# A change to a kernel

A Trainium2 kernel in Tile for eight cores. Each change is traced through the code before it is run; then its result is given, and at the end why.

## The inputs

From the reference program:

~~~python
D_MODEL = 4096
BATCH = 1
SEQ = 256
DEPTH = 1
MEM_LEN = 256
MIX_WIDTH = D_MODEL
DIFF_WIDTH = MIX_WIDTH // 2
FOURIER_WIDTH = MIX_WIDTH // 4
MEM_WIDTH = MIX_WIDTH - DIFF_WIDTH - FOURIER_WIDTH
DIFF_HEAD_DIM = 128
DIFF_HEADS = DIFF_WIDTH // (2 * DIFF_HEAD_DIM)
DIFF_V_DIM = 2 * DIFF_HEAD_DIM
FOURIER_GROUPS = 4
FOURIER_GROUP_DIM = FOURIER_WIDTH // FOURIER_GROUPS
MEM_HEADS = 4
MEM_HEAD_DIM = MEM_WIDTH // MEM_HEADS
Q_BLOCK = 128
RMS_EPS = 1e-6
LAMBDA_STD = 0.1
SPLIT_WIDTHS = (DIFF_WIDTH, DIFF_WIDTH, DIFF_WIDTH, DIFF_WIDTH,
                FOURIER_WIDTH, FOURIER_WIDTH,
                MEM_WIDTH, MEM_WIDTH)
IN_COLS = 4 * DIFF_WIDTH + 2 * FOURIER_WIDTH + 2 * MEM_WIDTH
kernel_name = 'hybrid_diffattn_fnet_memxattn_encoder'
_drawn_inputs = setup_float32
def setup_float32(seed: int = 0) -> dict:
    key = jax.random.key(0)
    ks = jax.random.split(key, 16)
    f32 = jnp.float32
    x = jax.random.normal(ks[0], (BATCH, SEQ, D_MODEL), f32)
    mem = jax.random.normal(ks[1], (BATCH, MEM_LEN, D_MODEL), f32)
    g_in = 1.0 + 0.02 * jax.random.normal(ks[2], (DEPTH, D_MODEL), f32)
    w_in = jax.random.normal(ks[3], (DEPTH, D_MODEL, IN_COLS), f32) * D_MODEL ** -0.5
    g_mem = 1.0 + 0.02 * jax.random.normal(ks[4], (DEPTH, D_MODEL), f32)
    w_mem_k = jax.random.normal(ks[5], (DEPTH, D_MODEL, MEM_WIDTH), f32) * D_MODEL ** -0.5
    w_mem_v = jax.random.normal(ks[6], (DEPTH, D_MODEL, MEM_WIDTH), f32) * D_MODEL ** -0.5
    lam_q1 = LAMBDA_STD * jax.random.normal(ks[7], (DEPTH, DIFF_HEAD_DIM), f32)
    lam_k1 = LAMBDA_STD * jax.random.normal(ks[8], (DEPTH, DIFF_HEAD_DIM), f32)
    lam_q2 = LAMBDA_STD * jax.random.normal(ks[9], (DEPTH, DIFF_HEAD_DIM), f32)
    lam_k2 = LAMBDA_STD * jax.random.normal(ks[10], (DEPTH, DIFF_HEAD_DIM), f32)
    g_subln = 1.0 + 0.02 * jax.random.normal(ks[11], (DEPTH, DIFF_V_DIM), f32)
    w_fourier = jax.random.normal(ks[12], (DEPTH, FOURIER_WIDTH, FOURIER_WIDTH), f32) * FOURIER_WIDTH ** -0.5
    w_out = jax.random.normal(ks[13], (DEPTH, MIX_WIDTH, D_MODEL), f32) * MIX_WIDTH ** -0.5
    g_final = 1.0 + 0.02 * jax.random.normal(ks[14], (D_MODEL,), f32)
    return {'x': x, 'mem': mem, 'g_in': g_in, 'w_in': w_in, 'g_mem': g_mem, 'w_mem_k': w_mem_k,
            'w_mem_v': w_mem_v, 'lam_q1': lam_q1, 'lam_k1': lam_k1, 'lam_q2': lam_q2, 'lam_k2': lam_k2,
            'g_subln': g_subln, 'w_fourier': w_fourier, 'w_out': w_out, 'g_final': g_final}
def setup_float32(seed=0):
    import zlib
    import numpy as np
    out = dict(_drawn_inputs(seed))
    spreads = {}
    factors = {'g_in': 4.2,
     'g_mem': 8.0,
     'lam_k1': 45.6,
     'lam_q2': 5.559,
     'lam_k2': 3.766,
     'g_subln': 30.589,
     'g_final': 7.747,
     'lam_q1': 3.979}
    for name, (base, spread) in spreads.items():
        noise = np.random.default_rng([zlib.crc32(name.encode()), seed]).standard_normal(out[name].shape)
        drawn = base * np.exp(spread * noise) if base else spread * noise
        out[name] = __import__('jax').numpy.asarray(drawn.astype(out[name].dtype))
    for name, factor in factors.items():
        out[name] = (out[name] * factor).astype(out[name].dtype)
    return out
def setup_inputs():
    return {k: jnp.asarray(v).astype(jnp.bfloat16) for k, v in setup_float32(0).items()}
~~~

## The kernel

This version passes the check below. Lines that stand in the diff are not repeated here, as marked.

~~~python
import numpy as np
import concourse.bass as bass
import concourse.tile as tile
from concourse import mybir
from concourse.kernels.custom_comms.mesh import tile_mesh_allgather_device
F32 = mybir.dt.float32
BF = mybir.dt.bfloat16
AF = mybir.ActivationFunctionType
ALU = mybir.AluOpType
AX = mybir.AxisListType
GROUPS = [list(range(8))]
D = 4096
S = 256
EPS = 1e-6
# ... lines 15 to 20 stand in the diff
        "w_out": (None, None, SHARD8),
    }
def kernel(tc, ins, outs):
    import ml_dtypes
    nc = tc.nc
    bf = ml_dtypes.bfloat16
    x, mem = ins["x"][0], ins["mem"][0]
    w_in = ins["w_in"][0]
    out = outs[0][0]
    def const(arr, name):
# ... lines 31 to 40 stand in the diff
    c_dist = const(dist.reshape(2, 128, 256).transpose(1, 0, 2).astype(bf), "c_dist")
# ... lines 42 to 125 stand in the diff
                    in_=ins["w_out"][0][q * 2048 + i * 1024 : q * 2048 + (i + 1) * 1024, :].rearrange("(c p) n -> p c n", p=128),
                )
        ones_f = cst.tile([128, 128], F32, name="ones_f")
        nc.vector.memset(ones_f[:], 1.0)
        ones_b = cst.tile([128, 128], BF, name="ones_b")
        nc.vector.memset(ones_b[:], 1.0)
        epst = cst.tile([128, 1], F32, name="epst")
# ... lines 133 to 216 stand in the diff
        nc.vector.tensor_reduce(ls[:], lp[:], axis=AX.X, op=ALU.add)
        le = cst.tile([128, 2], F32, name="le")
        nc.scalar.activation(le[:], ls[:], AF.Exp)
        lam = cst.tile([128, 4], F32, name="lam")
        nc.vector.scalar_tensor_tensor(lam[:, 0:1], le[:, 0:1], 0.2, le[:, 1:2], ALU.add, ALU.subtract)
        nc.vector.tensor_scalar(lam[:, 2:3], lam[:, 0:1], -1.0, None, ALU.mult)
        nc.vector.tensor_tensor(lam[:, 1:2], lam[:, 0:1], lam[:, 2:3], ALU.max)
        nc.vector.tensor_scalar(lam[:, 1:2], lam[:, 1:2], 1.0, None, ALU.add)
        nc.vector.reciprocal(lam[:, 1:2], lam[:, 1:2])
        nc.vector.tensor_tensor(lam[:, 2:3], lam[:, 2:3], lam[:, 1:2], ALU.mult)
# ... lines 227 to 241 stand in the diff
            e = wk.tile([128, 2, 256], F32, name="e", tag="e")
            sm = wk.tile([128, 2], F32, name="sm", tag="sm")
            for c in range(2):
                nc.scalar.activation(e[:, c, :], sc[:, c, :], AF.Exp, bias=mx[:, c : c + 1], accum_out=sm[:, c : c + 1])
            nc.vector.reciprocal(sm[:], sm[:])
            nc.vector.tensor_tensor(sm[:], sm[:], lam[:, 1:3], ALU.mult)
# ... lines 248 to 256 stand in the diff
                mm(oT[:, eh, :], v_sb[:, kh, eh * 128 : eh * 128 + 128], w_T[:, kh, :], eh == 0 and kh == 0, kh == 1)
        sq = cst.tile([128, 2, 256], BF, name="sq")
        nc.scalar.activation(sq[:], oT[:], AF.Square)
# ... lines 260 to 352 stand in the diff
            sm = wk.tile([128, 1], F32, name="msm", tag="sm")
            nc.scalar.activation(e[:], sp[:], AF.Exp, bias=mx[:], accum_out=sm[:])
# ... lines 355 to 393 stand in the diff
            tot = wk.tile([128, 1], F32, name="tot", tag="tot")
# ... lines 395 to 401 stand in the diff
~~~

## The check

Each version is built for the chip and then run in the instruction-level simulator with its race detector on. The run must end, and the outputs must be finite and agree with the reference within bounds. A version can fail by a data race, a semaphore race, a deadlock, NaN or inf, wrong values, a read of memory that it has not written, or a refusal by the build. The simulator fills memory that was never written with NaN and refuses most reads of bytes that still belong to an earlier tile. Tile gives a tile its slot at its first write; tiles of one tag take their slots in the order in which the code first writes them, while other ready work may be reordered; a deadlock over slots is found when the kernel is built.

## Change 1, to the kernel above

~~~diff
--- before.py
+++ after.py
@@ -15,6 +15,9 @@
 SHARD8 = ("core_a", "core_b", "hbm")
 def input_shard_spec():
     return {
+        "mem": (None, None, SHARD8),
+        "g_mem": (None, SHARD8),
+        "g_final": (SHARD8,),
         "w_mem_k": (None, None, SHARD8),
         "w_mem_v": (None, None, SHARD8),
         "w_fourier": (None, None, SHARD8),
@@ -31,10 +34,7 @@
         return nc.inline_tensor(np.ascontiguousarray(arr), name=name)
     t = np.arange(256)
     ang = 2 * np.pi * np.outer(t, t) / 256.0
-    C, Sn = np.cos(ang) / 16.0, np.sin(ang) / 16.0
-    dfts = np.concatenate([C[:, :129], Sn[:, 1:128]], axis=1)
-    c_dfts = const(dfts.reshape(2, 128, 256).transpose(1, 0, 2).astype(bf), "c_dfts")
-    fd = np.stack([0.5 * C, -0.5 * Sn], 0).reshape(2, 2, 128, 256).transpose(2, 0, 1, 3)
+    fd = np.stack([np.cos(ang), -np.sin(ang)], 0).reshape(2, 2, 128, 256).transpose(2, 0, 1, 3) / 16.0
     c_fd = const(fd.astype(bf), "c_fd")
     c_ident = const(np.eye(128).astype(bf), "c_ident")
     dist = np.abs(t[:, None] - t[None, :]).astype(np.float32)
@@ -42,84 +42,99 @@
     c_mask = const((np.arange(128)[:, None] % 32 == np.arange(32)[None, :]).astype(np.float32), "c_mask")
     slopes = np.array([2.0 ** (-8.0 * (h + 1) / 8) for h in range(8)], np.float32)
     c_slope = const(np.repeat(-slopes[:, None], 128, axis=1), "c_slope")
-    pid_sp = nc.sync.partition_id()
-    pid_pool = nc.gpsimd.partition_id()
     with (
         tc.tile_pool(name="cst", bufs=1) as cst,
         tc.tile_pool(name="big", bufs=1) as big,
         tc.tile_pool(name="wk", bufs=2) as wk,
         tc.tile_pool(name="ps", bufs=1, space=bass.MemoryType.PSUM) as ps,
     ):
-        raw = [big.tile([128, 8, 256], BF, name=f"xraw{q}", tag=f"raw{q}") for q in range(4)]
-        def load_raw(dst, src, q, engs):
-            v = src.rearrange("(T t) c -> t T c", t=32)
-            for b in range(4):
-                engs[b].dma_start(
-                    out=dst[32 * b : 32 * b + 32, :, :],
-                    in_=v[:, :, q * 1024 + b * 256 : q * 1024 + b * 256 + 256],
-                )
+        xflat = big.tile([128, 8320], BF, name="xflat", tag="xm")
+        xraw = xflat[:, 0:8192].rearrange("p (q T c) -> p q T c", q=4, T=8)
+        xv = x.rearrange("(T t) c -> t T c", t=32)
+        def load_x(q, b, eng):
+            eng.dma_start(
+                out=xraw[32 * b : 32 * b + 32, q], in_=xv[:, :, q * 1024 + b * 256 : q * 1024 + b * 256 + 256]
+            )
+        SEG = {"uz": 8192, "q": 0, "k": 2048, "v": 4096, "qz": 10240, "zd": 6144}
+        ORDER = ("uz", "q", "k", "v")
+        w1 = [big.tile([128, 4, 8, 256], BF, name=f"w1_{q}", tag=f"w1_{q}") for q in range(4)]
+        wq = [big.tile([128, 2, 8, 256], BF, name=f"wq_{q}", tag=f"wq_{q}") for q in range(4)]
+        W = {}
+        for q in range(4):
+            for i, s in enumerate(ORDER):
+                W[s, q] = w1[q][:, i]
+            W["qz", q] = wq[q][:, 0]
+            W["zd", q] = wq[q][:, 1]
+        for b in (0, 1):
+            load_x(0, b, nc.sync)
+        pid_sp = nc.sync.partition_id()
+        def load_w(s, q, j0=0, j1=8):
+            nc.sync.dma_start(
+                out=W[s, q][:, j0:j1, :],
+                in_=w_in[q * 1024 : (q + 1) * 1024, bass.ds(pid_sp * 256 + SEG[s], 256)].rearrange(
+                    "(p jj) n -> p jj n", jj=8
+                )[:, j0:j1, :],
+            )
         g1 = cst.tile([128, 4, 8], BF, name="g1")
-        gm = cst.tile([128, 4, 8], BF, name="gm")
-        w1 = [big.tile([128, 8, 1024], BF, name=f"w1_{q}", tag=f"w1_{q}") for q in range(4)]
-        wz = [big.tile([128, 8, 512], BF, name=f"wz_{q}", tag=f"wz_{q}") for q in range(4)]
-        def wsrc(q, base, n):
-            return w_in[q * 1024 : (q + 1) * 1024, bass.ds(pid_sp * n + base, n)].rearrange(
-                "(p jj) n -> p jj n", jj=8
-            )
-        load_raw(raw[0], x, 0, [nc.sync, nc.sync, nc.scalar, nc.scalar])
-        nc.gpsimd.dma_start(out=g1[:], in_=ins["g_in"][0].rearrange("(q p jj) -> p q jj", q=4, jj=8), )
+        gm = cst.tile([128, 4], BF, name="gm")
+        mask = cst.tile([128, 32], F32, name="mask")
+        nc.gpsimd.dma_start(out=g1[:], in_=ins["g_in"][0].rearrange("(q p jj) -> p q jj", q=4, jj=8))
+        for b in (2, 3):
+            load_x(0, b, nc.scalar)
+        for b in range(4):
+            load_x(1, b, nc.scalar)
+        nc.scalar.preload_act_table_set("natural_log_exp_and_others")
+        for j in (0, 4):
+            for s in ORDER:
+                load_w(s, 0, j, j + 4)
+        for b in range(4):
+            load_x(2, b, nc.gpsimd)
+        mraw = cst.tile([128, 8, 128], BF, name="mraw")
+        mv = mem.rearrange("(T t) c -> t T c", t=32)
+        for b in range(4):
+            nc.gpsimd.dma_start(out=mraw[32 * b : 32 * b + 32], in_=mv[:, :, b * 128 : b * 128 + 128])
+        nc.gpsimd.dma_start(out=gm[:], in_=ins["g_mem"][0].rearrange("(p jj) -> p jj", jj=4))
+        nc.gpsimd.dma_start(out=mask[:], in_=c_mask[:])
+        for b in range(4):
+            load_x(3, b, nc.sync)
         for q in range(1, 4):
-            load_raw(raw[q], x, q, [nc.gpsimd] * 4)
-        mask = cst.tile([128, 32], F32, name="mask")
-        nc.scalar.dma_start(out=mask[:], in_=c_mask[:])
-        for q in range(4):
-            nc.sync.dma_start(out=w1[q][:, :, 0:128], in_=wsrc(q, 8192, 128))
-            nc.sync.dma_start(out=w1[q][:, :, 128:384], in_=wsrc(q, 4096, 256))
-            nc.sync.dma_start(out=w1[q][:, :, 384:640], in_=wsrc(q, 0, 256))
-            nc.sync.dma_start(out=w1[q][:, :, 640:896], in_=wsrc(q, 2048, 256))
-            nc.sync.dma_start(out=w1[q][:, :, 896:1024], in_=wsrc(q, 10240, 128))
-        nc.gpsimd.dma_start(out=gm[:], in_=ins["g_mem"][0].rearrange("(q p jj) -> p q jj", q=4, jj=8))
-        ident = cst.tile([128, 128], BF, name="ident")
-        nc.gpsimd.dma_start(out=ident[:], in_=c_ident[:])
+            for s in ORDER:
+                load_w(s, q)
         distt = cst.tile([128, 2, 256], BF, name="distt")
-        nc.gpsimd.dma_start(out=distt[:], in_=c_dist[:])
+        nc.sync.dma_start(out=distt[:], in_=c_dist[:])
         slope = cst.tile([128, 1], F32, name="slope")
-        nc.gpsimd.dma_start(out=slope[:], in_=c_slope[bass.ds(pid_pool, 1), :].rearrange("o p -> p o"))
+        nc.sync.dma_start(out=slope[:], in_=c_slope[bass.ds(pid_sp, 1), :].rearrange("o p -> p o"))
         lamv = cst.tile([128, 4, 128], BF, name="lamv")
         for i, k in enumerate(("lam_q1", "lam_k1", "lam_q2", "lam_k2")):
             nc.gpsimd.dma_start(out=lamv[:, i, :], in_=ins[k][0:1, :].broadcast_to([128, 128]))
+        ident = cst.tile([128, 128], BF, name="ident")
+        nc.gpsimd.dma_start(out=ident[:], in_=c_ident[:])
         gsub = cst.tile([128, 2], BF, name="gsub")
         nc.gpsimd.dma_start(out=gsub[:], in_=ins["g_subln"][0].rearrange("(e p) -> p e", p=128))
+        for q in range(4):
+            load_w("qz", q)
+        wkt = [big.tile([128, 8, 4, 128], BF, name=f"wkt{i}") for i in range(2)]
+        for i, k in enumerate(("w_mem_k", "w_mem_v")):
+            for r in (0, 4):
+                nc.sync.dma_start(
+                    out=wkt[i][:, r : r + 4],
+                    in_=ins[k][0].rearrange("(r p jj) n -> p r jj n", p=128, jj=4)[:, r : r + 4],
+                )
+            if i == 0:
+                fd_t = cst.tile([128, 2, 2, 256], BF, name="fd_t")
+                nc.sync.dma_start(out=fd_t[:], in_=c_fd[:])
+                wf = cst.tile([128, 4, 2, 128], BF, name="wf")
+                nc.sync.dma_start(out=wf[:], in_=ins["w_fourier"][0].rearrange("(g a p) n -> p g a n", g=4, a=2))
+        for q in range(4):
+            load_w("zd", q)
         gfin = cst.tile([128, 512], BF, name="gfin")
-        nc.gpsimd.dma_start(
-            out=gfin[:], in_=ins["g_final"].rearrange("(o n) -> o n", o=1)[:, bass.ds(pid_pool * 512, 512)].broadcast_to([128, 512])
+        nc.sync.dma_start(out=gfin[:], in_=ins["g_final"].rearrange("(o n) -> o n", o=1).broadcast_to([128, 512]))
+        xres = cst.tile([128, 2, 512], BF, name="xres")
+        nc.sync.dma_start(
+            out=xres[:], in_=x.rearrange("(h p) c -> p h c", p=128)[:, :, bass.ds(pid_sp * 512, 512)]
         )
-        xres = cst.tile([128, 2, 512], BF, name="xres")
-        nc.gpsimd.dma_start(
-            out=xres[:], in_=x.rearrange("(h p) c -> p h c", p=128)[:, :, bass.ds(pid_pool * 512, 512)]
-        )
-        dfts_t = cst.tile([128, 2, 256], BF, name="dfts_t")
-        nc.gpsimd.dma_start(out=dfts_t[:], in_=c_dfts[:])
-        fd_t = cst.tile([128, 2, 2, 256], BF, name="fd_t")
-        nc.gpsimd.dma_start(out=fd_t[:], in_=c_fd[:])
-        wf = cst.tile([128, 4, 2, 128], BF, name="wf")
-        nc.gpsimd.dma_start(out=wf[:], in_=ins["w_fourier"][0].rearrange("(g a p) n -> p g a n", g=4, a=2))
-        for q in range(4):
-            nc.sync.dma_start(out=wz[q][:, :, 0:256], in_=wsrc(q, 6144, 256))
-            nc.sync.dma_start(out=wz[q][:, :, 256:384], in_=wsrc(q, 9216, 128))
-            nc.sync.dma_start(out=wz[q][:, :, 384:512], in_=wsrc(q, 11264, 128))
-        mraw = [big.tile([128, 8, 256], BF, name=f"mraw{q}", tag=f"raw{q}") for q in range(4)]
-        for q in range(4):
-            load_raw(mraw[q], mem, q, [nc.sync] * 4)
-        wkv = [big.tile([128, 8, 256], BF, name=f"wkv{q}") for q in range(4)]
-        for q in range(4):
-            for i, k in enumerate(("w_mem_k", "w_mem_v")):
-                nc.sync.dma_start(
-                    out=wkv[q][:, :, i * 128 : i * 128 + 128],
-                    in_=ins[k][0][q * 1024 : (q + 1) * 1024, :].rearrange("(p jj) n -> p jj n", jj=8),
-                )
         wo = [big.tile([128, 16, 512], BF, name=f"wo{q}", tag=f"w1_{q}") for q in range(2)]
-        for q in range(2):
+        for q in (1, 0):
             for i in range(2):
                 nc.sync.dma_start(
                     out=wo[q][:, 8 * i : 8 * i + 8, :],
@@ -133,84 +148,85 @@
         nc.vector.memset(epst[:], EPS)
         g1f = cst.tile([128, 4, 8], F32, name="g1f")
         nc.vector.tensor_copy(g1f[:], g1[:])
-        def prep(rawt, gf, nm):
-            xTt = big.tile([128, 4, 8, 256], BF, name=f"{nm}T", tag=("xT" if nm == "x" else "w1_2"))
-            xT = [xTt[:, q] for q in range(4)]
-            part = cst.tile([128, 4, 8], F32, name=f"{nm}part")
-            for q in range(4):
-                for jj in range(8):
-                    tr = wk.tile([128, 256], BF, name="tr", tag="tr", bufs=4)
-                    nc.vector.transpose(
-                        tr[:].rearrange("p (T t) -> p T t", t=32),
-                        rawt[q][:].rearrange("p T (i jj) -> p T i jj", jj=8)[:, :, :, jj],
-                    )
-                    nc.scalar.activation(xT[q][:, jj, :], tr[:], AF.Copy, scale=gf[:, q, jj : jj + 1])
-            for q in range(4):
-                for T in range(8):
-                    junk = wk.tile([128, 256], BF, name="junk", tag="junk", bufs=1)
-                    nc.scalar.activation(junk[:], rawt[q][:, T, :], AF.Square, accum_out=part[:, q, T : T + 1])
-            return xT, part
+        def mm(o, l, r, first, last):
+            nc.tensor.matmul(o, l, r, start=first, stop=last, skip_group_check=True)
+        xT = big.tile([128, 4, 8, 256], BF, name="xT")
+        xpart = cst.tile([128, 4, 8], F32, name="xpart")
+        def prep_x(q):
+            for jj in range(8):
+                tr = wk.tile([128, 256], BF, name="tr", tag="tr", bufs=4)
+                nc.vector.transpose(
+                    tr[:].rearrange("p (T t) -> p T t", t=32),
+                    xraw[:, q].rearrange("p T (i jj) -> p T i jj", jj=8)[:, :, :, jj],
+                )
+                if q == 0:
+                    nc.scalar.activation(xT[:, q, jj, :], tr[:], AF.Copy, scale=g1f[:, q, jj : jj + 1])
+                else:
+                    nc.vector.tensor_scalar(xT[:, q, jj, :], tr[:], g1f[:, q, jj : jj + 1], None, ALU.mult)
+            for T in range(8):
+                junk = wk.tile([128, 256], BF, name="junk", tag="junk", bufs=1)
+                nc.scalar.activation(junk[:], xraw[:, q, T, :], AF.Square, accum_out=xpart[:, q, T : T + 1])
         def stats(part, nm):
             ps1 = cst.tile([128, 8], F32, name=f"{nm}ps1")
-            nc.vector.tensor_reduce(ps1[:], part[:].rearrange("p q T -> p T q"), axis=AX.X, op=ALU.add)
+            nc.vector.tensor_reduce(ps1[:], part, axis=AX.X, op=ALU.add)
             md = wk.tile([128, 8, 32], F32, name=f"{nm}md", tag="md", bufs=1)
             nc.vector.tensor_tensor(
                 md[:], ps1[:].unsqueeze(2).to_broadcast([128, 8, 32]), mask[:].unsqueeze(1).to_broadcast([128, 8, 32]), ALU.mult
             )
             mdf = md[:].rearrange("p T t -> p (T t)")
             pst = ps.tile([128, 260], F32, name=f"{nm}pst", tag="w", bufs=3)
-            nc.tensor.matmul(pst[:, 0:256], ones_f[:], mdf, start=True, stop=True, skip_group_check=True)
+            mm(pst[:, 0:256], ones_f[:], mdf, True, True)
             for h in range(2):
-                nc.tensor.matmul(
-                    pst[:, 256 + 2 * h : 257 + 2 * h], mdf[:, h * 128 : h * 128 + 128], ones_f[:, 0:1],
-                    start=False, stop=True, skip_group_check=True,
-                )
+                mm(pst[:, 256 + 2 * h : 257 + 2 * h], mdf[:, h * 128 : h * 128 + 128], ones_f[:, 0:1], False, True)
             R = cst.tile([128, 260], F32, name=f"{nm}R")
             nc.scalar.activation(R[:, 0:256], pst[:, 0:256], AF.Ln, scale=1.0 / D, bias=epst[:])
             nc.scalar.activation(R[:, 256:260:2], pst[:, 256:260:2], AF.Ln, scale=1.0 / D, bias=epst[:])
             nc.scalar.activation(R[:, 0:256], R[:, 0:256], AF.Exp, scale=-0.5)
             nc.scalar.activation(R[:, 256:260:2], R[:, 256:260:2], AF.Exp, scale=-0.5)
             return R
-        xT, xpart = prep(raw, g1f, "x")
-        R = stats(xpart, "x")
-        uv = [ps.tile([128, 384], F32, name=f"uv{h}", tag=f"A{h}") for h in range(2)]
-        qT = ps.tile([128, 2, 256], F32, name="qTp", tag="A2")
-        kT = ps.tile([128, 2, 256], F32, name="kTp", tag="A3")
-        qmT = ps.tile([128, 256], F32, name="qmTp", tag="A4")
-        def mm(o, l, r, first, last):
-            nc.tensor.matmul(o, l, r, start=first, stop=last, skip_group_check=True)
-        for q in range(4):
-            for jj in range(8):
+        acc = {s: ps.tile([128, 2, 256], F32, name=f"{s}p", tag=f"A{i}") for i, s in enumerate(ORDER)}
+        def proj(s, q, j0=0, j1=8):
+            for jj in range(j0, j1):
                 f, l = (q == 0 and jj == 0), (q == 3 and jj == 7)
-                xc = xT[q][:, jj, :]
-                w = w1[q][:, jj, :]
-                for h in range(2):
-                    mm(uv[h][:], xc[:, h * 128 : h * 128 + 128], w[:, 0:384], f, l)
+                xc = xT[:, q, jj, :]
+                w = W[s, q][:, jj, :]
                 for c in range(2):
-                    mm(qT[:, c, :], w[:, 384 + c * 128 : 512 + c * 128], xc, f and c == 0, l)
-                for c in range(2):
-                    mm(kT[:, c, :], w[:, 640 + c * 128 : 768 + c * 128], xc, f and c == 0, l)
-                mm(qmT[:], w[:, 896:1024], xc, f, l)
-        u_sb = cst.tile([128, 2, 128], BF, name="u_sb")
-        v_sb = cst.tile([128, 2, 256], BF, name="v_sb")
-        for h in range(2):
-            nc.scalar.activation(u_sb[:, h, :], uv[h][:, 0:128], AF.Copy, scale=R[:, 256 + 2 * h : 257 + 2 * h])
-            nc.scalar.activation(v_sb[:, h, :], uv[h][:, 128:384], AF.Copy, scale=R[:, 256 + 2 * h : 257 + 2 * h])
-        q_sb = cst.tile([128, 2, 256], BF, name="q_sb")
-        k_sb = cst.tile([128, 2, 256], BF, name="k_sb")
+                    if s == "v":
+                        mm(acc[s][:, c, :], xc[:, c * 128 : c * 128 + 128], w, f and c == 0, l)
+                    else:
+                        mm(acc[s][:, c, :], w[:, c * 128 : c * 128 + 128], xc, f and c == 0, l)
+        prep_x(0)
+        for j in (0, 4):
+            for s in ORDER:
+                proj(s, 0, j, j + 4)
+        prep_x(1)
+        for s in ORDER:
+            proj(s, 1)
+        prep_x(2)
+        prep_x(3)
+        gmf = cst.tile([128, 4], F32, name="gmf")
+        nc.vector.tensor_copy(gmf[:], gm[:])
+        msnd = cst.tile([128, 1040], BF, name="msnd")
+        for jj in range(4):
+            tr = wk.tile([128, 256], BF, name="tr", tag="tr", bufs=4)
+            nc.vector.transpose(
+                tr[:].rearrange("p (T t) -> p T t", t=32),
+                mraw[:].rearrange("p T (i jj) -> p T i jj", jj=4)[:, :, :, jj],
+            )
+            nc.vector.tensor_scalar(msnd[:, jj * 256 : jj * 256 + 256], tr[:], gmf[:, jj : jj + 1], None, ALU.mult)
+        for T in range(8):
+            junk = wk.tile([128, 256], BF, name="junk", tag="junk", bufs=1)
+            nc.scalar.activation(
+                junk[:, 0:128], mraw[:, T, :], AF.Square, accum_out=msnd[:, 1024 + 2 * T : 1026 + 2 * T].bitcast(F32)
+            )
+        mflat = big.tile([128, 8320], BF, name="mflat", tag="xm")
+        m_all = mflat[:].rearrange("p (r f) -> p r f", r=8)
+        tile_mesh_allgather_device(tc, m_all, msnd[:], "R p f -> S p R f", replica_groups=GROUPS)
+        for s in ORDER:
+            proj(s, 2)
+        R = stats(xpart[:].rearrange("p q T -> p T q"), "x")
         Rb = R[:, 0:256]
-        for c in range(2):
-            nc.vector.scalar_tensor_tensor(q_sb[:, c, :], qT[:, c, :], 128.0 ** -0.5, Rb, ALU.mult, ALU.mult)
-            nc.vector.tensor_tensor(k_sb[:, c, :], kT[:, c, :], Rb, ALU.mult)
-        qk_snd = cst.tile([128, 2, 256], BF, name="qk_snd")
-        nc.vector.scalar_tensor_tensor(qk_snd[:, 0, :], qmT[:], 1.0 / 16.0, Rb, ALU.mult, ALU.mult)
-        vtp = ps.tile([128, 256], F32, name="vtp", tag="w", bufs=3)
-        for h in range(2):
-            mm(vtp[:], u_sb[:, h, :], dfts_t[:, h, :], h == 0, h == 1)
-        vt = cst.tile([128, 256], BF, name="vt")
-        nc.scalar.copy(vt[:], vtp[:])
-        vt_all = cst.tile([128, 8, 256], BF, name="vt_all")
-        tile_mesh_allgather_device(tc, vt_all[:], vt[:], "R p f -> S p R f", replica_groups=GROUPS)
+        Rb2 = Rb.unsqueeze(1).to_broadcast([128, 2, 256])
         lp = wk.tile([128, 2, 128], F32, name="lp", tag="e")
         nc.vector.tensor_tensor(lp[:], lamv[:, 0::2, :], lamv[:, 1::2, :], ALU.mult)
         ls = cst.tile([128, 2], F32, name="ls")
@@ -227,15 +243,42 @@
         nc.vector.scalar_tensor_tensor(lam[:, 3:4], lam[:, 1:2], EPS, lam[:, 1:2], ALU.mult, ALU.mult)
         gs = cst.tile([128, 2], F32, name="gs")
         nc.vector.tensor_scalar(gs[:], gsub[:], 0.8 * 0.5, None, ALU.mult)
-        wTp = [ps.tile([128, 2, 128], BF, name=f"wTp{h}", tag="w", bufs=3) for h in range(2)]
-        w_T = cst.tile([128, 2, 256], BF, name="w_T")
+        proj("uz", 3)
+        uz_snd = cst.tile([128, 2, 256], BF, name="uz_snd")
+        nc.vector.tensor_tensor(uz_snd[:], acc["uz"][:], Rb2, ALU.mult)
+        uz_all = big.tile([128, 16, 256], BF, name="uz_all")
+        tile_mesh_allgather_device(
+            tc, uz_all[:].rearrange("p (r e) t -> p r (e t)", r=8), uz_snd[:].rearrange("p e t -> p (e t)"),
+            "R p f -> S p R f", replica_groups=GROUPS,
+        )
+        proj("q", 3)
+        q_sb = cst.tile([128, 2, 256], BF, name="q_sb")
+        nc.vector.scalar_tensor_tensor(q_sb[:], acc["q"][:], 128.0 ** -0.5, Rb2, ALU.mult, ALU.mult)
+        proj("k", 3)
+        kt = wk.tile([128, 2, 256], F32, name="kt", tag="sc")
+        nc.vector.tensor_tensor(kt[:], acc["k"][:], Rb2, ALU.mult)
+        k_hi = cst.tile([128, 2, 256], BF, name="k_hi")
+        k_lo = cst.tile([128, 2, 256], BF, name="k_lo")
+        nc.scalar.copy(k_hi[:], kt[:])
+        nc.vector.tensor_tensor(k_lo[:], kt[:], k_hi[:], ALU.subtract)
+        proj("v", 3)
+        v_sb = cst.tile([128, 2, 256], BF, name="v_sb")
+        for h in range(2):
+            nc.scalar.activation(v_sb[:, h, :], acc["v"][:, h, :], AF.Copy, scale=R[:, 256 + 2 * h : 257 + 2 * h])
+        acc["qz"] = ps.tile([128, 2, 256], F32, name="qzp", tag="A4")
+        sps = []
         for h in range(2):
             sp = ps.tile([128, 2, 256], F32, name="sp", tag="w", bufs=3)
             for c in range(2):
-                mm(sp[:, c, :], q_sb[:, c, h * 128 : h * 128 + 128], k_sb[:, c, :], c == 0, True)
+                mm(sp[:, c, :], q_sb[:, c, h * 128 : h * 128 + 128], k_hi[:, c, :], c == 0, False)
+                mm(sp[:, c, :], q_sb[:, c, h * 128 : h * 128 + 128], k_lo[:, c, :], False, True)
+            sps.append(sp)
+        proj("qz", 0)
+        wbs = []
+        for h in range(2):
             sc = wk.tile([128, 2, 256], F32, name="sc", tag="sc")
             nc.vector.scalar_tensor_tensor(
-                sc[:], distt[:, h, :].unsqueeze(1).to_broadcast([128, 2, 256]), slope[:], sp[:], ALU.mult, ALU.add
+                sc[:], distt[:, h, :].unsqueeze(1).to_broadcast([128, 2, 256]), slope[:], sps[h][:], ALU.mult, ALU.add
             )
             mx = wk.tile([128, 2], F32, name="mx", tag="mx")
             nc.vector.tensor_reduce(mx[:], sc[:], axis=AX.X, op=ALU.max, negate=True)
@@ -248,9 +291,31 @@
             nc.vector.tensor_scalar(e[:, 1, :], e[:, 1, :], sm[:, 1:2], None, ALU.mult)
             wb = wk.tile([128, 256], BF, name="wb", tag="wb")
             nc.vector.scalar_tensor_tensor(wb[:], e[:, 0, :], sm[:, 0:1], e[:, 1, :], ALU.mult, ALU.add)
+            wbs.append(wb)
+        for q in range(1, 4):
+            proj("qz", q)
+        qz_snd = cst.tile([128, 2, 256], BF, name="qz_snd")
+        nc.vector.scalar_tensor_tensor(qz_snd[:], acc["qz"][:], 1.0 / 16.0, Rb2, ALU.mult, ALU.mult)
+        qz_all = big.tile([128, 16, 256], BF, name="qz_all")
+        tile_mesh_allgather_device(
+            tc, qz_all[:].rearrange("p (r e) t -> p r (e t)", r=8), qz_snd[:].rearrange("p e t -> p (e t)"),
+            "R p f -> S p R f", replica_groups=GROUPS,
+        )
+        w_T = cst.tile([128, 2, 256], BF, name="w_T")
+        for h in range(2):
+            wTp = ps.tile([128, 2, 128], BF, name="wTp", tag="w", bufs=3)
             for kh in range(2):
-                nc.tensor.transpose(wTp[h][:, kh, :], wb[:, kh * 128 : kh * 128 + 128], ident[:])
-            nc.scalar.copy(w_T[:, :, h * 128 : h * 128 + 128], wTp[h][:])
+                nc.tensor.transpose(wTp[:, kh, :], wbs[h][:, kh * 128 : kh * 128 + 128], ident[:])
+            nc.scalar.copy(w_T[:, :, h * 128 : h * 128 + 128], wTp[:])
+        Rm = stats(m_all[:, :, 1024:1040].bitcast(F32).rearrange("p r T -> p T r"), "m")
+        kmT = ps.tile([128, 256], F32, name="kmT", tag="A0")
+        for r in range(8):
+            for jj in range(4):
+                mm(kmT[:], wkt[0][:, r, jj, :], m_all[:, r, jj * 256 : jj * 256 + 256], r + jj == 0, r == 7 and jj == 3)
+        km_snd = cst.tile([128, 256], BF, name="km_snd")
+        nc.vector.tensor_tensor(km_snd[:], kmT[:], Rm[:, 0:256], ALU.mult)
+        km_all = big.tile([128, 8, 256], BF, name="km_all")
+        tile_mesh_allgather_device(tc, km_all[:], km_snd[:], "R p f -> S p R f", replica_groups=GROUPS)
         oT = ps.tile([128, 2, 256], F32, name="oT", tag="w", bufs=3)
         for eh in range(2):
             for kh in range(2):
@@ -260,93 +325,55 @@
         og = cst.tile([128, 2, 256], F32, name="og")
         for eh in range(2):
             nc.vector.tensor_scalar(og[:, eh, :], oT[:, eh, :], gs[:, eh : eh + 1], None, ALU.mult)
+        PQ = cst.tile([128, 4, 2, 2, 128], BF, name="PQ")
+        for wh in range(2):
+            for r in range(2):
+                pp = ps.tile([128, 4, 128], F32, name="pp", tag="w", bufs=3)
+                for a in range(2):
+                    mm(pp[:], fd_t[:, wh, a, r * 128 : r * 128 + 128], wf[:, :, a, :], a == 0, a == 1)
+                nc.scalar.copy(PQ[:, :, r, wh, :], pp[:])
         ssp = ps.tile([128, 256], F32, name="ssp", tag="w", bufs=3)
         for eh in range(2):
             mm(ssp[:], ones_b[:], sq[:, eh, :], eh == 0, eh == 1)
         Ro = cst.tile([128, 256], F32, name="Ro")
         nc.scalar.activation(Ro[:], ssp[:], AF.Ln, scale=1.0 / 256, bias=lam[:, 3:4])
         nc.scalar.activation(Ro[:], Ro[:], AF.Exp, scale=-0.5)
-        for eh in range(2):
-            nc.vector.tensor_tensor(og[:, eh, :], og[:, eh, :], Ro[:], ALU.mult)
-        PQ = cst.tile([128, 2, 4, 2, 128], BF, name="PQ")
+        nc.vector.tensor_tensor(og[:], og[:], Ro[:].unsqueeze(1).to_broadcast([128, 2, 256]), ALU.mult)
+        vmp = ps.tile([128, 2, 128], F32, name="vmp", tag="A1")
+        for r in range(8):
+            for jj in range(4):
+                for h in range(2):
+                    mm(vmp[:, h, :], m_all[:, r, jj * 256 + h * 128 : jj * 256 + h * 128 + 128], wkt[1][:, r, jj, :],
+                       r + jj + h == 0, r == 7 and jj == 3)
+        vm = cst.tile([128, 2, 128], BF, name="vm")
+        for h in range(2):
+            nc.vector.tensor_scalar(vm[:, h, :], vmp[:, h, :], Rm[:, 256 + 2 * h : 257 + 2 * h], 8.0, ALU.mult, ALU.mult)
+        Gp = ps.tile([128, 2, 2, 128], F32, name="Gp", tag="w", bufs=3)
+        for h in range(2):
+            for r8 in range(8):
+                mm(Gp[:, h], uz_all[:, r8, h * 128 : h * 128 + 128], PQ[:, r8 // 2, r8 % 2], r8 + h == 0, r8 == 7)
+        Gt = cst.tile([128, 2, 2, 128], BF, name="Gt")
         for wh in range(2):
-            for r in range(2):
-                pp = ps.tile([128, 4, 128], F32, name="pp", tag="w", bufs=3)
-                for a in range(2):
-                    mm(pp[:], fd_t[:, wh, a, r * 128 : r * 128 + 128], wf[:, :, a, :], a == 0, a == 1)
-                nc.scalar.copy(PQ[:, wh, :, r, :], pp[:])
-        zdT = ps.tile([128, 2, 256], F32, name="zdT", tag="A2")
-        zfm = ps.tile([128, 2, 256], F32, name="zfm", tag="A3")
-        for c, acc in ((0, zdT), (1, zfm)):
-            for q in range(4):
-                for jj in range(8):
-                    f, l = (q == 0 and jj == 0), (q == 3 and jj == 7)
-                    for i in range(2):
-                        col = c * 256 + i * 128
-                        mm(acc[:, i, :], wz[q][:, jj, col : col + 128], xT[q][:, jj, :], f and i == 0, l)
-        def silu2(acc, nm):
-            z = wk.tile([128, 2, 256], F32, name=f"{nm}z", tag="z")
-            nc.vector.tensor_tensor(z[:], acc[:], Rb.unsqueeze(1).to_broadcast([128, 2, 256]), ALU.mult)
-            th = wk.tile([128, 2, 256], F32, name=f"{nm}th", tag="e")
-            nc.scalar.activation(th[:], z[:], AF.Tanh, scale=0.5)
-            nc.vector.scalar_tensor_tensor(z[:], th[:], 1.0, z[:], ALU.add, ALU.mult)
-            return z
-        zd = silu2(zdT, "zd")
-        yd = cst.tile([128, 2, 256], BF, name="yd")
-        nc.vector.tensor_tensor(yd[:], og[:], zd[:], ALU.mult)
-        yall = big.tile([128, 2, 8, 512], BF, name="yall", tag="w1_3")
-        yd_all = yall[:, 0]
-        tile_mesh_allgather_device(
-            tc, yd_all, yd[:].rearrange("p e t -> p (e t)"), "R p f -> S p R f", replica_groups=GROUPS
-        )
-        ab = ps.tile([128, 256], F32, name="ab", tag="w", bufs=3)
-        for r8 in range(8):
-            g, r = r8 // 2, r8 % 2
-            mm(ab[:, 0:129], PQ[:, 0, g, r, :], vt_all[:, r8, 0:129], r8 == 0, r8 == 7)
-            mm(ab[:, 129:256], PQ[:, 1, g, r, :], vt_all[:, r8, 129:256], False, r8 == 7)
-        abs_ = wk.tile([128, 256], F32, name="abs_", tag="e")
-        nc.scalar.copy(abs_[:], ab[:])
-        yfr = cst.tile([128, 256], F32, name="yfr")
-        nc.vector.tensor_copy(yfr[:, 0:129:128], abs_[:, 0:129:128])
-        nc.vector.tensor_tensor(yfr[:, 1:128], abs_[:, 1:128], abs_[:, 129:256], ALU.add)
-        nc.vector.tensor_tensor(yfr[:, 255:128:-1], abs_[:, 1:128], abs_[:, 129:256], ALU.subtract)
-        zf = silu2(zfm, "zf")
-        yfm = cst.tile([128, 2, 256], BF, name="yfm")
-        nc.vector.tensor_tensor(yfm[:, 0, :], yfr[:], zf[:, 0, :], ALU.mult)
-        gmf = cst.tile([128, 4, 8], F32, name="gmf")
-        nc.vector.tensor_copy(gmf[:], gm[:])
-        mT, mpart = prep(mraw, gmf, "m")
-        Rm = stats(mpart, "m")
-        kmT = ps.tile([128, 256], F32, name="kmT", tag="A4")
-        vmp = ps.tile([128, 2, 128], F32, name="vmp", tag="A2")
-        for q in range(4):
-            for jj in range(8):
-                f, l = (q == 0 and jj == 0), (q == 3 and jj == 7)
-                mm(kmT[:], wkv[q][:, jj, 0:128], mT[q][:, jj, :], f, l)
-        nc.vector.tensor_tensor(qk_snd[:, 1, :], kmT[:], Rm[:, 0:256], ALU.mult)
-        qk_all = big.tile([128, 8, 512], BF, name="qk_all", tag="wz_2")
-        tile_mesh_allgather_device(
-            tc, qk_all[:], qk_snd[:].rearrange("p e t -> p (e t)"), "R p f -> S p R f", replica_groups=GROUPS
-        )
-        for q in range(4):
-            for jj in range(8):
-                f, l = (q == 0 and jj == 0), (q == 3 and jj == 7)
-                for h in range(2):
-                    mm(vmp[:, h, :], mT[q][:, jj, h * 128 : h * 128 + 128], wkv[q][:, jj, 128:256], f and h == 0, l)
-        vm = cst.tile([128, 2, 128], BF, name="vm")
-        for h in range(2):
-            nc.vector.tensor_scalar(vm[:, h, :], vmp[:, h, :], Rm[:, 256 + 2 * h : 257 + 2 * h], 0.5, ALU.mult, ALU.mult)
+            nc.scalar.activation(Gt[:, :, wh, :], Gp[:, :, wh, :], AF.Copy, scale=0.5 if wh == 0 else -0.5)
         pid_dve = nc.vector.partition_id()
+        pair0 = (pid_dve // 2) * 2
+        acc["zd"] = ps.tile([128, 2, 256], F32, name="zdp", tag="A2")
         sel = cst.tile([128, 2, 2, 256], BF, name="sel")
-        pair0 = (pid_dve // 2) * 2
-        nc.vector.tensor_copy(
-            sel[:].rearrange("p r e t -> p r (e t)"), qk_all[:, bass.ds(pair0, 2), :]
-        )
-        pmT = cst.tile([128, 2, 256], BF, name="pmT")
+        zsel = cst.tile([128, 2, 256], BF, name="zsel")
+        nc.vector.tensor_copy(zsel[:, 0:1, :], uz_all[:, bass.ds(pid_dve + 8, 1), :])
+        nc.vector.tensor_copy(zsel[:, 1:2, :], qz_all[:, bass.ds(pid_dve + 8, 1), :])
+        nc.vector.tensor_copy(sel[:, 0], qz_all[:, bass.ds(pair0, 2), :])
+        nc.vector.tensor_copy(sel[:, 1], km_all[:, bass.ds(pair0, 2), :])
+        proj("zd", 0)
+        smp = []
         for h in range(2):
             sp = ps.tile([128, 256], F32, name="smp", tag="w", bufs=3)
             for r in range(2):
-                mm(sp[:], sel[:, r, 0, h * 128 : h * 128 + 128], sel[:, r, 1, :], r == 0, r == 1)
+                mm(sp[:], sel[:, 0, r, h * 128 : h * 128 + 128], sel[:, 1, r, :], r == 0, r == 1)
+            smp.append(sp)
+        wbs = []
+        for h in range(2):
+            sp = smp[h]
             mx = wk.tile([128, 1], F32, name="mmx", tag="mx")
             nc.vector.tensor_reduce(mx[:], sp[:], axis=AX.X, op=ALU.max, negate=True)
             e = wk.tile([128, 256], F32, name="me", tag="e")
@@ -355,39 +382,66 @@
             nc.vector.reciprocal(sm[:], sm[:])
             wb = wk.tile([128, 256], BF, name="mwb", tag="wb")
             nc.vector.tensor_scalar(wb[:], e[:], sm[:], None, ALU.mult)
+            wbs.append(wb)
+        th = wk.tile([128, 2, 256], F32, name="th", tag="th", bufs=1)
+        sz = wk.tile([128, 2, 256], F32, name="sz", tag="sz", bufs=1)
+        for i, s in ((0, 0.5), (1, 8.0)):
+            nc.scalar.activation(th[:, i, :], zsel[:, i, :], AF.Tanh, scale=s)
+            nc.vector.scalar_tensor_tensor(sz[:, i, :], th[:, i, :], 1.0, zsel[:, i, :], ALU.add, ALU.mult)
+        yfm = cst.tile([128, 2, 256], BF, name="yfm")
+        proj("zd", 1)
+        yfp = ps.tile([128, 256], F32, name="yfp", tag="w", bufs=3)
+        for wh in range(2):
+            for h in range(2):
+                mm(yfp[:], Gt[:, h, wh, :], fd_t[:, wh, h, :], wh + h == 0, wh + h == 2)
+        nc.vector.tensor_tensor(yfm[:, 0, :], yfp[:], sz[:, 0, :], ALU.mult)
+        pmT = cst.tile([128, 2, 256], BF, name="pmT")
+        for h in range(2):
             tp = ps.tile([128, 2, 128], BF, name="mtp", tag="w", bufs=3)
             for kh in range(2):
-                nc.tensor.transpose(tp[:, kh, :], wb[:, kh * 128 : kh * 128 + 128], ident[:])
+                nc.tensor.transpose(tp[:, kh, :], wbs[h][:, kh * 128 : kh * 128 + 128], ident[:])
             nc.scalar.copy(pmT[:, :, h * 128 : h * 128 + 128], tp[:])
+        proj("zd", 2)
         omT = ps.tile([128, 256], F32, name="omT", tag="w", bufs=3)
         for kh in range(2):
             mm(omT[:], vm[:, kh, :], pmT[:, kh, :], kh == 0, kh == 1)
-        nc.vector.tensor_tensor(yfm[:, 1, :], omT[:], zf[:, 1, :], ALU.mult)
-        yfm_all = yall[:, 1]
+        nc.vector.tensor_tensor(yfm[:, 1, :], omT[:], sz[:, 1, :], ALU.mult)
+        yfm_all = big.tile([128, 8, 512], BF, name="yfm_all", tag="w1_2")
         tile_mesh_allgather_device(
-            tc, yfm_all, yfm[:].rearrange("p e t -> p (e t)"), "R p f -> S p R f", replica_groups=GROUPS
+            tc, yfm_all[:], yfm[:].rearrange("p e t -> p (e t)"), "R p f -> S p R f", replica_groups=GROUPS
         )
-        op = [ps.tile([128, 512], F32, name=f"op{h}", tag=f"A{h}") for h in range(2)]
-        for h in range(2):
-            for r8 in range(8):
-                for e in range(2):
-                    ch = 2 * r8 + e
-                    mm(op[h][:], yd_all[:, r8, e * 256 + h * 128 : e * 256 + h * 128 + 128], wo[0][:, ch, :], ch == 0, False)
-        gather = []
-        gott = big.tile([128, 2, 8, 257], F32, name="gott", tag="xT")
+        proj("zd", 3)
+        z = wk.tile([128, 2, 256], F32, name="zz", tag="sc")
+        nc.vector.tensor_tensor(z[:], acc["zd"][:], Rb2, ALU.mult)
+        zt = wk.tile([128, 2, 256], F32, name="zt", tag="e")
+        nc.scalar.activation(zt[:], z[:], AF.Tanh, scale=0.5)
+        nc.vector.scalar_tensor_tensor(z[:], zt[:], 1.0, z[:], ALU.add, ALU.mult)
+        yd = cst.tile([128, 2, 256], BF, name="yd")
+        nc.vector.tensor_tensor(yd[:], og[:], z[:], ALU.mult)
+        yd_all = big.tile([128, 8, 512], BF, name="yd_all", tag="w1_3")
+        tile_mesh_allgather_device(
+            tc, yd_all[:], yd[:].rearrange("p e t -> p (e t)"), "R p f -> S p R f", replica_groups=GROUPS
+        )
+        op = [ps.tile([128, 512], F32, name=f"op{h}", tag=f"A{3 + h}") for h in range(2)]
         for h in range(2):
             for e in range(2):
                 for r8 in range(8):
                     mm(op[h][:], yfm_all[:, r8, e * 256 + h * 128 : e * 256 + h * 128 + 128], wo[1][:, e * 8 + r8, :],
-                       False, e == 1 and r8 == 7)
+                       e + r8 == 0, False)
+        gather = []
+        for h in range(2):
+            for r8 in range(8):
+                for e in range(2):
+                    mm(op[h][:], yd_all[:, r8, e * 256 + h * 128 : e * 256 + h * 128 + 128], wo[0][:, 2 * r8 + e, :],
+                       False, r8 == 7 and e == 1)
             hs = wk.tile([128, 512], F32, name="hs", tag="sc")
             nc.vector.tensor_tensor(hs[:], op[h][:], xres[:, h, :], ALU.add)
             snd = wk.tile([128, 257], F32, name="snd", tag="snd")
             junk = wk.tile([128, 512], BF, name="hjunk", tag="hjunk", bufs=1)
             nc.scalar.activation(junk[:], hs[:], AF.Square, accum_out=snd[:, 256:257])
             nc.vector.tensor_tensor(snd[:, 0:256].bitcast(BF), hs[:], gfin[:], ALU.mult)
-            got = gott[:, h]
-            tile_mesh_allgather_device(tc, got, snd[:], "R p f -> S p R f", replica_groups=GROUPS)
+            got = big.tile([128, 8, 257], F32, name=f"got{h}", tag=f"wq_{h}")
+            tile_mesh_allgather_device(tc, got[:], snd[:], "R p f -> S p R f", replica_groups=GROUPS)
             gather.append(got)
         for h in range(2):
             got = gather[h]
@@ -395,7 +449,7 @@
             nc.vector.tensor_reduce(tot[:], got[:, :, 256:257].rearrange("p r o -> p (r o)"), axis=AX.X, op=ALU.add)
             nc.scalar.activation(tot[:], tot[:], AF.Ln, scale=1.0 / D, bias=epst[:])
             nc.scalar.activation(tot[:], tot[:], AF.Exp, scale=-0.5)
-            fin = big.tile([128, 8, 512], BF, name=f"fin{h}", tag=f"wz_{h}")
+            fin = big.tile([128, 8, 512], BF, name=f"fin{h}", tag=f"wq_{2 + h}")
             nc.vector.tensor_scalar(fin[:, 0:6, :], got[:, 0:6, 0:256].bitcast(BF), tot[:], None, ALU.mult)
             nc.scalar.activation(fin[:, 6:8, :], got[:, 6:8, 0:256].bitcast(BF), AF.Copy, scale=tot[:])
             nc.sync.dma_start(out=out[h * 128 : h * 128 + 128, :].rearrange("p (r n) -> p r n", r=8), in_=fin[:])
~~~

### Trace

1. Hunks in order.
   - Shard spec: `mem`, `g_mem` and `g_final` become per-core eighths.
   - Constants: `c_dfts` goes; `c_fd` becomes cos and minus sin over 16.
   - Loads: `xflat` (tag `xm`), `w1`, `wq`, `mraw`, `wkt`; `wo` is loaded 1 then 0; pid reads on gpsimd go.
   - Prep: `prep_x`, `msnd`, a gather of prepared memory into `mflat` (tag `xm`).
   - Projections: `acc` on A0 to A3, qz on A4; gathers `uz_all`, `qz_all`, `km_all`.
   - Differential attention: `k_hi`/`k_lo`, `sps`, `wbs`.
   - Fourier: `PQ`, `Gp`, `Gt`, `yfp`.
   - Tail: `zsel`, `sel`, `op` on A3 and A4, `got` on wq_0/1, `fin` on wq_2/3.

2. Do the weight columns mean what later code assumes? The widths put q, k, v, zd at 0, 2048, 4096, 6144, then Fourier u at 8192, zf at 9216, memory q at 10240, zm at 11264. `SEG["uz"]` with pid*256 gives cores 0 to 3 the 1024 u columns and cores 4 to 7 zf. Viewed as 16 chunks of 128, `uz_all` holds u in 0..7 and zf in 8..15. `uz_all[:, bass.ds(pid_dve + 8, 1), :]` reads chunk 8 on core 0 and 15 on core 7, inside 16. In `qz_all`, `pair0` gives chunks 0,1 for cores 0,1 and 6,7 for cores 6,7, the two halves of a 256-wide head. These indices hold.

3. Does the sharded memory use the same channel order as its weights? `mraw[32 * b : 32 * b + 32]` takes columns b*128..+128. With `(i jj)`, jj=4, the 32x32 transpose puts channel b*128+4i+jj on partition 32b+i, which is channel 4p+jj. `gm` uses `"(p jj)"` and `wkt` uses `"(r p jj) n"`. First trip (r=0, jj=0) and last (r=7, jj=3) therefore contract matching channels. The eight fp32 sums sit at bytes 2048+4T of a 2080-byte row, aligned to 4; `1024:1040` bitcast gives 8 values for each r. `stats` sums r and then partitions through `ones_f`, over all 4096 channels.

4. Is the Fourier sign right? PQ is W times cos/16 (wh=0) and times −sin/16 (wh=1), since the DFT matrix is symmetric. `Gt` scales by 0.5 and −0.5, so wh=1 holds +0.5·U·S·W; contraction with `fd_t[:, 1]` = −S yields −0.5·S·U·S·W. The sum is half of CUCW − SUSW, and `sz[:, 0]` is z(1+tanh(z/2)). `PQ[:, r8 // 2, r8 % 2]` picks group and half for chunks 0, 3, 7 as (0,0), (1,1), (3,1). The values agree.

5. Is the memory gate scaled consistently? `qz_snd` carries 1/16 for q and z alike. `(1, 8.0)` makes tanh(8·z/16) = tanh(z/2), and `sz[:, 1]` is short by 16; `vm` is multiplied by 8, giving 16·0.5. The product is exactly silu.

6. PSUM flags. In `proj` the first matmul of a bank has start at q=0, jj=0, c=0; c=1 has start False. The Trainium skill on PSUM says a start clears bits over the whole bank, so c=1 overwrites clear columns and later trips accumulate. `Gp` fills one 2 KiB bank (2·2·128·4), starting only at r8+h=0. `vmp` starts at r+jj+h=0 and `op` at e+r8=0. In `sps`, start is c=0 on k_hi only; k_lo accumulates. No group restarts a neighbour.

7. PSUM slots: five A tags and three `w` make eight banks. kmT reuses A0 after `uz_snd`, vmp A1 after `q_sb`, zd A2 after `kt`, op0 A3 after `v_sb`, op1 A4 after `qz_snd`. In `w`, two `sps` live until both `sc` writes, before `wTp`; two `smp` plus `yfp` fill three, and `mtp` waits for the exps already queued. Each release depends only on earlier code, so no cycle appears.

8. Tag reuse in SBUF. `mflat` waits for the last reads of `xraw`, which are in `prep_x(3)`, written before the gather. `wo[1]` waits on `proj(*, 1)` and `wo[0]` on `proj(*, 0)`; those weights are loaded earlier on the sync queue. `yfm_all` and `yd_all` follow `proj(*, 2)` and `proj(*, 3)`. `got` needs all reads of wq_0/1, over after `proj("zd", 1)`. How the gather tells a peer that its destination is free is inside the callee and not printed.

9. `wk`: `wbs` keeps two `wb` tiles, bufs 2; the transposes read both before `mwb`. `kt` and two `sc` share two slots; `kt` ends at `k_lo`. The `e` tag runs lp, e, e, me, me, zt, each read promptly. No held pair exceeds its slots.

10. Operands: `scalar_tensor_tensor(q_sb[:], acc["q"][:], ..., Rb2, ...)` has one PSUM input and one SBUF input. The gpsimd DMAs touch only SBUF and DRAM. `junk[:, 0:128]` is written without use. `gm`, `mask`, `gsub`, `lamv`, `fd_t` and `wf` are all loaded before first use. Output chunks: `wo[1][:, e * 8 + r8]` matches Fourier and then memory rows, `wo[0][:, 2 * r8 + e]` head rows.

11. Space per partition, padded to 32 bytes. `big`: xm 16640, w1 65536, wq 2·8224+2·8192=32832 (`got` is 8224), xT 16384, wkt 16384, uz_all and qz_all 16384, km_all 4096; total 168256. `cst`: 40832, the largest being PQ 4096, R twice 1056, msnd 2080, and og, mraw, fd_t, wf, xres, sel at 2048 each. `wk`: 2048+512+1024+4096+64+4096+64+1024+2048+2048+2112+1024+64 = 20224. Sum: 229312.

12. Is that too much? The active size is 229376, so 64 bytes stay free. The Trainium skill on SBUF gives about 208 KiB (212992) usable once the 16 KiB SWDGE descriptor scratch is taken out; against that figure the kernel is 16320 bytes over. The old kernel, near 207264, fits either figure and decides nothing. The change also drops every gpsimd DMA whose address comes from a partition id, though plain gpsimd loads remain. Whether this build reserves the scratch is not in the printed lines. This stays the one open danger.

13. Weighing: the arithmetic, flags, indices, slots and ordering close. The riskiest new access is the gather into `mflat` over `xflat`'s slot, closed by its shared tag `xm` after `prep_x(3)`. The space total fits the physical partition by 64 bytes, and fails if the scratch is held back, which would be a refusal by the build. The forecast is a pass, with that refusal as the main alternative.

Verdict before the run: it passes the check (chance of passing: 62 in 100).

### Result

The version was refused by the build.

~~~text
ValueError: Not enough space for pool "wk" with 19.75 kb per partition, max_allocated=0 in MemoryType.SB. There was 3.65625 kb per partition left
Pool allocated at kernel.py:59
~~~

## Trying a fix

Step 12 found this: the scratch is held back. "wk" needs 19.75 kb, 20224 bytes; 3.65625 kb, 3744, are left. The gap is 16480, against 16320 in the step. `uz_all`, `qz_all` and `km_all` can give up 20480 by taking slots whose weights were already read.

~~~diff
--- before.py
+++ after.py
@@ -114,5 +114,5 @@
         for q in range(4):
             load_w("qz", q)
-        wkt = [big.tile([128, 8, 4, 128], BF, name=f"wkt{i}") for i in range(2)]
+        wkt = [big.tile([128, 8, 4, 128], BF, name=f"wkt{i}", tag=f"wkt{i}") for i in range(2)]
         for i, k in enumerate(("w_mem_k", "w_mem_v")):
             for r in (0, 4):
@@ -247,5 +247,5 @@
         uz_snd = cst.tile([128, 2, 256], BF, name="uz_snd")
         nc.vector.tensor_tensor(uz_snd[:], acc["uz"][:], Rb2, ALU.mult)
-        uz_all = big.tile([128, 16, 256], BF, name="uz_all")
+        uz_all = big.tile([128, 16, 256], BF, name="uz_all", tag="w1_2")
         tile_mesh_allgather_device(
             tc, uz_all[:].rearrange("p (r e) t -> p r (e t)", r=8), uz_snd[:].rearrange("p e t -> p (e t)"),
@@ -297,5 +297,5 @@
         qz_snd = cst.tile([128, 2, 256], BF, name="qz_snd")
         nc.vector.scalar_tensor_tensor(qz_snd[:], acc["qz"][:], 1.0 / 16.0, Rb2, ALU.mult, ALU.mult)
-        qz_all = big.tile([128, 16, 256], BF, name="qz_all")
+        qz_all = big.tile([128, 16, 256], BF, name="qz_all", tag="w1_3")
         tile_mesh_allgather_device(
             tc, qz_all[:].rearrange("p (r e) t -> p r (e t)", r=8), qz_snd[:].rearrange("p e t -> p (e t)"),
@@ -315,5 +315,5 @@
         km_snd = cst.tile([128, 256], BF, name="km_snd")
         nc.vector.tensor_tensor(km_snd[:], kmT[:], Rm[:, 0:256], ALU.mult)
-        km_all = big.tile([128, 8, 256], BF, name="km_all")
+        km_all = big.tile([128, 8, 256], BF, name="km_all", tag="wkt0")
         tile_mesh_allgather_device(tc, km_all[:], km_snd[:], "R p f -> S p R f", replica_groups=GROUPS)
         oT = ps.tile([128, 2, 256], F32, name="oT", tag="w", bufs=3)
~~~

The pools shrink by 8192 + 8192 + 4096 bytes, so "wk" should fit with 4000 to spare. Each gather follows the last read of its slot: `proj("v", 2)`, `proj("v", 3)` and the `kmT` matmuls. `yfm_all` and `yd_all` come after the `Gp`, `zsel` and `sel` reads, so no slot cycle appears. The risk is a fault hidden by the refusal, chiefly in the unprinted gather's handling of reused destinations or in the values; a pass remains likelier. Chance of passing: 77 in 100.

The patched version produced NaN or inf.

~~~text
concourse.bass_interp.WorkerFailure: Worker process crashed during simulation: 1 (exit code 1), 4 (exit code 1), 5 (exit code 1)
Worker 1 raised bass_rust.NonfiniteError: msnd_510 has 4 nan elements, 0.0030048076923076925%
(The other workers' errors are in this exception's `raised`, and on stderr.)
~~~

### A second try, on top of the first

The space fault is gone: the patched version builds and runs, and a fault that the refusal hid now shows. Worker 1 names `msnd` with 4 nan elements; 4 of its 128 * 1040 is the printed 0.0030048%. The tile is BF, but `accum_out` stores fp32 sums in columns 1024 to 1039. The gather sends all columns as bf16, so the low half of each sum is read as a bf16 number. Those mantissa bits are arbitrary, and an all-ones exponent field among them is a NaN. Workers 4 and 5 likely stop on the same thing; their errors are not printed. `msnd` sets this off, and `mflat` is the gather's destination. They have to be F32, as `snd` and `got` are: a packed fp32 word takes its exponent from a finite bf16 high half. Every reader must follow.

~~~diff
--- before.py
+++ after.py
@@ -207,5 +207,5 @@
         gmf = cst.tile([128, 4], F32, name="gmf")
         nc.vector.tensor_copy(gmf[:], gm[:])
-        msnd = cst.tile([128, 1040], BF, name="msnd")
+        msnd = cst.tile([128, 520], F32, name="msnd")
         for jj in range(4):
             tr = wk.tile([128, 256], BF, name="tr", tag="tr", bufs=4)
@@ -214,11 +214,11 @@
                 mraw[:].rearrange("p T (i jj) -> p T i jj", jj=4)[:, :, :, jj],
             )
-            nc.vector.tensor_scalar(msnd[:, jj * 256 : jj * 256 + 256], tr[:], gmf[:, jj : jj + 1], None, ALU.mult)
+            nc.vector.tensor_scalar(msnd[:, jj * 128 : jj * 128 + 128].bitcast(BF), tr[:], gmf[:, jj : jj + 1], None, ALU.mult)
         for T in range(8):
             junk = wk.tile([128, 256], BF, name="junk", tag="junk", bufs=1)
             nc.scalar.activation(
-                junk[:, 0:128], mraw[:, T, :], AF.Square, accum_out=msnd[:, 1024 + 2 * T : 1026 + 2 * T].bitcast(F32)
-            )
-        mflat = big.tile([128, 8320], BF, name="mflat", tag="xm")
+                junk[:, 0:128], mraw[:, T, :], AF.Square, accum_out=msnd[:, 512 + T : 513 + T]
+            )
+        mflat = big.tile([128, 4160], F32, name="mflat", tag="xm")
         m_all = mflat[:].rearrange("p (r f) -> p r f", r=8)
         tile_mesh_allgather_device(tc, m_all, msnd[:], "R p f -> S p R f", replica_groups=GROUPS)
@@ -308,9 +308,9 @@
                 nc.tensor.transpose(wTp[:, kh, :], wbs[h][:, kh * 128 : kh * 128 + 128], ident[:])
             nc.scalar.copy(w_T[:, :, h * 128 : h * 128 + 128], wTp[:])
-        Rm = stats(m_all[:, :, 1024:1040].bitcast(F32).rearrange("p r T -> p T r"), "m")
+        Rm = stats(m_all[:, :, 512:520].rearrange("p r T -> p T r"), "m")
         kmT = ps.tile([128, 256], F32, name="kmT", tag="A0")
         for r in range(8):
             for jj in range(4):
-                mm(kmT[:], wkt[0][:, r, jj, :], m_all[:, r, jj * 256 : jj * 256 + 256], r + jj == 0, r == 7 and jj == 3)
+                mm(kmT[:], wkt[0][:, r, jj, :], m_all[:, r, jj * 128 : jj * 128 + 128].bitcast(BF), r + jj == 0, r == 7 and jj == 3)
         km_snd = cst.tile([128, 256], BF, name="km_snd")
         nc.vector.tensor_tensor(km_snd[:], kmT[:], Rm[:, 0:256], ALU.mult)
@@ -344,5 +344,5 @@
             for jj in range(4):
                 for h in range(2):
-                    mm(vmp[:, h, :], m_all[:, r, jj * 256 + h * 128 : jj * 256 + h * 128 + 128], wkt[1][:, r, jj, :],
+                    mm(vmp[:, h, :], m_all[:, r, jj * 128 + h * 64 : jj * 128 + h * 64 + 64].bitcast(BF), wkt[1][:, r, jj, :],
                        r + jj + h == 0, r == 7 and jj == 3)
         vm = cst.tile([128, 2, 128], BF, name="vm")
~~~

Each row keeps its 2080 bytes: 512 words hold the 1024 bf16 values and 8 words the sums, now read as fp32. Slots, sizes and byte order stay the same, so the fit holds. The finite bf16 pairs cannot form a nonfinite fp32 word. The new risk is `bitcast` after an index on `r`, while slices of `got` already use it; the other is a race or a wrong value later in the run. A pass is likelier. Chance of passing: 80 in 100.

The patched version passed the check.

The run confirms that `uz_all`, `qz_all` and `km_all` fit in reused slots, which cures the refusal. The second patch only quiets the check: the gather moves the same 2080 bytes per row. No hunk was tested alone, and the patched version was not run on a chip. It gives up separate slots, so each gather's destination waits for its slot's earlier reads. "is a NaN" is too strong: with zero mantissa bits it is an infinity. "Step 12 found this: the scratch is held back" is too strong as well: the step gave the figure and left open whether the build holds the scratch back. "They have to be F32" is too strong as well: F32 serves the check alone, since the bytes are the same under either dtype.

## Why change 1 failed

The Trainium skill's SBUF page decides the first fault: of 224 KiB active per partition, about 208 KiB, 212992 bytes, is usable after the 16 KiB descriptor scratch. The kernel before the change sums to 207264 and fits; the change adds 22048 net, 20736 in `big` and 1312 in `cst`. No printed line accounts for the 160 bytes between the step's overrun and the message's.

The second rule is the check's: outputs must be finite, and so must the values that the gather reads here, in the dtype under which it reads them. Before the change no gather carried fp32 sums in a BF tile; `snd` packed bf16 pairs into F32, the safe direction. The raw bytes of a sum are valid as fp32 and need not be finite as two bf16 numbers. The gather's source and destination had one dtype, so no cast was asked for and the bytes should arrive intact, though the callee's lines are not printed; `stats` reads the sums back as fp32.

On a chip. The build refuses this version, so no program exists and nothing reaches a chip.

The trace in hindsight. Step 11's tile sums were right; step 12 went wrong in how it used them. It found "against that figure the kernel is 16320 bytes over", then set the result aside with "Whether this build reserves the scratch is not in the printed lines", and step 13 leaned on the 64-byte fit to the active size. The printed code still issues `nc.gpsimd.dma_start` loads, which the SBUF page calls SWDGE, with descriptors that need the scratch. Dropping the partition-id addresses on gpsimd changes nothing there. Refusal should have been the forecast.

The trace named no second fault. Step 3 checked the alignment and count of the sums in `msnd` and their fp32 reading in `stats`, but not the bf16 reading of the same columns by the gather between them. The patched version reads each row as F32 there.

To carry over. When a change adds or enlarges SBUF slots in a nearly full kernel, total the pools in bytes and compare with the roughly 208 KiB per partition that the SBUF page calls usable on trn2, not with the 224 KiB active size. When one row packs two dtypes, check it also under the dtype in which it is transferred.
